# A change to a kernel

A Trainium2 kernel in Tile. Each change is traced through the code before it is run; then its result is given, and at the end why.

## The inputs

From the reference program:

~~~python
D_MODEL = 1024
BATCH = 1
SEQ = 512
DEPTH = 2
N_EVEN = (DEPTH + 1) // 2
N_ODD = DEPTH // 2
D_FF = 2816
POOL_WINDOWS = (2, 4, 8, 16)
POOL_GROUPS = len(POOL_WINDOWS)
POOL_DIM = D_MODEL // 2
POOL_GROUP_DIM = POOL_DIM // POOL_GROUPS
MLA_HEADS = 8
QK_NOPE_DIM = D_MODEL // 16
QK_ROPE_DIM = D_MODEL // 32
QK_HEAD_DIM = QK_NOPE_DIM + QK_ROPE_DIM
V_HEAD_DIM = D_MODEL // 16
Q_LORA_RANK = 3 * D_MODEL // 8
KV_LORA_RANK = D_MODEL // 4
ROPE_THETA = 10000.0
Q_BLOCK = 128
MIX_IN_EVEN = POOL_DIM + Q_LORA_RANK + KV_LORA_RANK + QK_ROPE_DIM
MIX_OUT_EVEN = POOL_DIM + MLA_HEADS * V_HEAD_DIM
CONV_DIM = D_MODEL
CONV_WIDTH = 3
NORM_EPS = 1e-6
DEPTH_2 = 1
MIX_WIDTH = D_MODEL
FNET_WIDTH = MIX_WIDTH // 2
FNET_GROUPS = 4
FNET_GROUP_DIM = FNET_WIDTH // FNET_GROUPS
HEAD_DIM = 64
N_Q_HEADS = (MIX_WIDTH - FNET_WIDTH) // HEAD_DIM
N_KV_HEADS = 2
GQA_GROUP = N_Q_HEADS // N_KV_HEADS
ATTN_WIDTH = N_Q_HEADS * HEAD_DIM
KV_WIDTH = N_KV_HEADS * HEAD_DIM
GRID_W = 64
def setup_inputs(seed=0):
    out = dict(first_inputs(seed))
    for name, value in second_inputs(seed + 1).items():
        if name != "x":
            out[name + "_2"] = value
    return out
def setup_inputs(seed=0):
    import zlib
    import numpy as np
    out = dict(_drawn_inputs(seed))
    spreads = {}
    factors = {'a_q_a_norm': 8.0,
     'a_kv_a_norm': 5.697,
     'a_q_head_norm': 8.0,
     'a_k_head_norm': 8.0,
     'ffn1_norm_2': 4.35,
     'mix_norm_2': 3.957,
     'fnet_b_2': 29.45,
     'q_norm_2': 8.0,
     'k_norm_2': 8.0,
     'ffn2_norm_2': 4.732}
    for name, (base, spread) in spreads.items():
        noise = np.random.default_rng([zlib.crc32(name.encode()), seed]).standard_normal(out[name].shape)
        drawn = base * np.exp(spread * noise) if base else spread * noise
        out[name] = __import__('jax').numpy.asarray(drawn.astype(out[name].dtype))
    for name, factor in factors.items():
        out[name] = (out[name] * factor).astype(out[name].dtype)
    return out
~~~

## The kernel

This version passes the check below. Parts that the changes do not touch are left out, as marked.

~~~python
import heapq
import itertools
from contextlib import ExitStack
import numpy as np
import concourse.bacc as bacc
import concourse.bass as bass
import concourse.tile as tile
from concourse import mybir
from concourse.bass_utils import run_bass_kernel_spmd
F32 = mybir.dt.float32
F32R = mybir.dt.float32r
AF = mybir.ActivationFunctionType
ALU = mybir.AluOpType
AX = mybir.AxisListType
PSUM = bass.MemoryType.PSUM
P = 128
S = 512
D = 1024
KD = D // P
EPS = 1e-6
THETA = 10000.0
NEG = -3.0e38
UNIT = 1032
V_NORM = 0
V_QA = 80
V_KVA = 83
V_QN = 85
V_KN = 86
V_QR = 87
V_QS = 88
V_KR = 89
V_PS = 90
V_CW = 94
V_FB = 118
V_Q2 = 122
V_K2 = 123
V_N = 124
T_COS, T_SIN, T_C2, T_S2, T_MASK = range(5)
WIDE = 16 + S
S_ONE = 0
S_ALL = 128
S_TWO = 192
S_FOUR = 256
S_FOLD = 320
S_BACK = 448
S_ROPE = 960
S_N = 1216
ROWS = 32
def _pack(w):
    k, m = w.shape
    return w.reshape(k // P, P, m // P, P).transpose(2, 1, 0, 3).reshape(m // P, P, k)
def _cols(v):
    return v.reshape(-1, P).T
def _ffn(gate, up, down):
    f = gate.shape[1]
    nf = f // P
    full = nf * P
    gu = np.stack([_pack(gate[:, :full]), _pack(up[:, :full])], 1)
    out = {"gu": gu}
    if f > full:
        mixed = np.concatenate([gate[:, full:], up[:, full:]], 1)
        out["gx"] = _pack(mixed)[0]
        down = np.concatenate([down, down[full:]], 0)
    out["wd"] = _pack(down)
    return out
def _halves(w):
    return np.stack(
        [_pack(w[h * 512 : h * 512 + 512]).reshape(4, 2, P, 512).transpose(0, 2, 1, 3).reshape(4, P, 1024) for h in range(2)]
    )
def _swap(a):
    n = a.shape[-1] // 2
    return np.concatenate([a[..., n:], a[..., :n]], -1)
def _constants():
# ... lines 74 to 81 left out
    row, col = np.repeat(np.arange(8, dtype=f32), 64), np.tile(np.arange(64, dtype=f32), 8)
# ... lines 83 to 98 left out
    s[:64, S_FOLD : S_FOLD + P] = np.tile(np.eye(32, dtype=f32), (2, 4))
# ... lines 100 to 107 left out
    dch = (np.concatenate([np.cos(ch), np.sin(ch)], 1) / 256.0).astype(f32)
# ... lines 109 to 111 left out
def layout(i):
# ... lines 113 to 121 left out
    v[:, V_QN], v[:, V_KN] = np.tile(qh[:64], 2), np.tile(kh[:64], 2)
    v[:, V_QR], v[:, V_QS] = np.tile(qh[64:], 4), np.tile(_swap(qh[64:]), 4)
    v[:, V_KR] = np.tile(np.concatenate([kh[64:], _swap(kh[64:])]), 2)
# ... lines 125 to 153 left out
    w = i["w_in_2"]
    o["b_in"] = _pack(np.concatenate([w[:, 1024:1280], w[:, 512:1024], w[:, :512]], 1))
    o["b_fw"] = i["fnet_w_2"].transpose(1, 0, 2).reshape(P, 512)
    o["b_out"] = _halves(i["w_out_2"])
    return {k: np.ascontiguousarray(a) for k, a in o.items()}
class Net:
    def __init__(self, tc, ctx, t, out, dbg=None):
        self.tc, self.nc, self.t, self.out, self.dbg = tc, tc.nc, t, out, dbg or {}
        nc = self.nc
        self.cp = ctx.enter_context(tc.tile_pool(name="cp", bufs=1))
        self.raws = ctx.enter_context(tc.tile_pool(name="raws", bufs=3))
        self.wts = ctx.enter_context(tc.tile_pool(name="wts", bufs=4))
        self.slabs = ctx.enter_context(tc.tile_pool(name="slabs", bufs=64))
        self.tiny = ctx.enter_context(tc.tile_pool(name="tiny", bufs=8))
        self.ps = ctx.enter_context(tc.tile_pool(name="ps", bufs=8, space=PSUM))
        self.x = [self.cp.tile([P, S], F32, tag=f"x{k}", name=f"x{k}") for k in range(KD)]
        self.vec = self.cp.tile([P, V_N], F32, tag="vec", name="vec")
        self.pe, self.queue, self.count = 0.0, [], itertools.count()
        self.order, self.raw, self.ready, self.loaded, self.used = [], [], [], 0, 0
        self.eps = self.cp.tile([P, 1], F32, tag="eps", name="eps")
        nc.vector.memset(self.eps, EPS)
    def mm(self, out, w, x, start, stop):
        self.nc.tensor.matmul(out, w, x, start=start, stop=stop)
        self.pe += x.free_size() / 2400.0
    def after(self, us, f):
        heapq.heappush(self.queue, (self.pe + us, next(self.count), f))
    def tick(self, everything=False):
        while self.queue and (everything or self.queue[0][0] <= self.pe):
            heapq.heappop(self.queue)[-1]()
    def wide(self, dt=F32, name="s"):
        return self.slabs.tile([P, WIDE], dt, tag="s", name=name)
    def slab(self, dt=F32, name="s"):
        return self.wide(dt, name)[:, :S]
    def bank(self, name="b"):
        return self.ps.tile([P, S], F32, tag="b", name=name)[:, :]
    def table(self, k):
        o = self.slab(name="table")
        self.nc.sync.dma_start(o, self.t["tables"][k])
        return o
    def v(self, i, a=0, b=P):
        return self.vec[a:b, i : i + 1]
    def order_ffn(self, name):
        gu, nk = self.t[name + "gu"], self.t[name + "wd"].shape[2] // P
        keys = [(name + "gu", f, e) for f in range(gu.shape[0]) for e in range(2)]
        keys += [(name + "gx",)] * (name + "gx" in self.t)
        return keys + [(name + "wd", d, slice(None), slice(k * P, min(k + 8, nk) * P)) for d in range(KD) for k in range(0, nk, 8)]
    def order_a(self):
        keys = [("a_in", m) for m in range(7)] + [("a_kup",), ("a_in", 7)]
        keys += [("a_in", 8), ("a_qup", 4), ("a_qup", 6), ("a_in", 9), ("a_qup", 5), ("a_qup", 7)]
        keys += [("a_vup",)] + [("a_qup", m) for m in range(4)] + [("a_pool",)]
        return keys + [("a_out", h, u) for h in range(2) for u in range(4)]
    def order_b(self):
        keys = [("b_in", m) for m in range(6)] + [("b_fw",), ("dch",)]
        keys += [("b_in", m) for m in range(6, 10)] + [("dsq", 0), ("dsq", 1)]
        return keys + [("b_out", h, u) for h in range(2) for u in range(4)]
    def order_c(self):
        return [("c_in", c, e) for c in range(8) for e in range(3)] + [("c_out", m) for m in range(KD)]
    def load(self):
        if len(self.order) > self.loaded:
            key = self.order[self.loaded]
            src = self.t[key[0]][key[1:]] if key[1:] else self.t[key[0]]
            r = self.raws.tile([P, UNIT], F32, tag="r", name="r")
            self.nc.sync.dma_start(r[:, : src.shape[-1]], src)
            self.raw.append((r, src.shape[-1]))
            self.loaded += 1
    def prepare(self):
        if self.raw:
            r, n = self.raw.pop(0)
            w = self.wts.tile([P, 2, UNIT], F32R, tag="w", name="w")
            self.nc.scalar.activation(w[:, 0, :n], r[:, :n], AF.Copy)
            self.nc.vector.tensor_tensor(w[:, 1, :n], r[:, :n], w[:, 0, :n].bitcast(F32), op=ALU.subtract)
            self.ready.append(w)
            self.load()
    def weight(self, key):
        assert key == self.order[self.used], (key, self.order[self.used])
        self.used += 1
        self.top_up()
        return self.ready.pop(0)
    def top_up(self):
        while self.raw and len(self.ready) < 3:
            self.prepare()
    def parts(self, src, hi, lo, scale=None):
        if scale is None:
            self.nc.scalar.activation(hi, src, AF.Copy)
            self.nc.vector.tensor_tensor(lo, src, hi.bitcast(F32), op=ALU.subtract)
        else:
            self.nc.scalar.activation(hi, src, AF.Copy, scale=scale)
            self.nc.vector.scalar_tensor_tensor(lo, src, scale, hi.bitcast(F32), op0=ALU.mult, op1=ALU.subtract)
    def split(self, src, scale=None):
        hi, lo = self.slab(F32R, "hi"), self.slab(F32R, "lo")
        self.parts(src, hi[:, :], lo[:, :], scale)
        return hi, lo
    def mm3(self, out, w, col, x, first, last):
        a, b = w[:, 0, col : col + P], w[:, 1, col : col + P]
        self.mm(out, a, x[0], first, False)
        self.mm(out, a, x[1], False, False)
        self.mm(out, b, x[0], False, last)
    def linear(self, src, xs):
        w = self.weight(src)
        p = self.bank()
        for k, x in enumerate(xs):
            self.mm3(p, w, k * P, x, k == 0, k == len(xs) - 1)
            self.tick()
        return p
    def rsqrt(self, m, n):
        nc = self.nc
        s, y, a, t, r = (self.slab(name=k) for k in ("rs", "ry", "ra", "rt", "rr"))
        nc.scalar.activation(s, m, AF.Sqrt, bias=self.eps, scale=1.0 / n)
        nc.vector.tensor_scalar(a, m, -0.5 / n, -0.5 * EPS, op0=ALU.mult, op1=ALU.add)
        nc.vector.reciprocal(y, s)
        nc.vector.tensor_tensor(t, y, y, op=ALU.mult)
        nc.vector.tensor_tensor(t, t, a, op=ALU.mult)
        nc.vector.scalar_tensor_tensor(r, t, 1.5, y, op0=ALU.add, op1=ALU.mult)
        return r
    def begin_norm(self, n):
        self.gain, self.acc, self.xg = V_NORM + 8 * n, None, []
    def x_ready(self, k, operand=True):
        if operand:
            self.xg.append(self.split(self.x[k], self.v(self.gain + k)))
        self.x_square(k)
    def x_square(self, k):
        nc, x = self.nc, self.x[k]
        if self.acc is None:
            self.acc = self.slab(name="acc")
            nc.scalar.activation(self.acc, x, AF.Square)
        else:
            q = self.slab(name="sq")
            nc.scalar.activation(q, x, AF.Square)
            nc.gpsimd.tensor_tensor(self.acc, self.acc, q, op=ALU.add)
    def end_norm(self):
        self.tick(True)
        self.acc = self.split(self.acc)
        p = self.bank("tot")
        for e in range(2):
            self.mm(p, self.sel[:, S_ONE : S_ONE + P], self.acc[e], e == 0, e == 1)
        return self.rsqrt(p, D)
    def debug(self, name):
        if name in self.dbg:
            for k in range(KD):
                self.nc.sync.dma_start(self.dbg[name][k], self.x[k])
    def ffn(self, name, norm, last=False):
        nc, t = self.nc, self.t
        nf = t[name + "gu"].shape[0]
        xg = self.xg
        r = None
        hs = []
        for f in range(nf):
            pg = self.linear((name + "gu", f, 0), xg)
            if r is None:
                r = self.end_norm()
            pu = self.linear((name + "gu", f, 1), xg)
            hs.append(self.split(self.gated(pg, pu, r, 0, P)))
        tail = None
        if name + "gx" in t:
            p = self.linear((name + "gx",), xg)
            h = self.gated(p, p, r, 64, 64)
            tail = self.slab(F32R, "tail")
            self.parts(h[:64, :], tail[:64, :], tail[64:, :])
        self.begin_norm(norm)
        nk = nf + (tail is not None)
        for d in range(KD):
            p = self.bank()
            for k0 in range(0, nk, 8):
                n = min(8, nk - k0)
                w = self.weight((name + "wd", d, slice(None), slice(k0 * P, (k0 + n) * P)))
                for k in range(k0, k0 + n):
                    if k < nf:
                        self.mm3(p, w, (k - k0) * P, hs[k], k == 0, k == nk - 1)
                    else:
                        for part in range(2):
                            nc.tensor.matmul(p, w[:, part, (k - k0) * P : (k - k0 + 1) * P], tail, start=False, stop=part == 1)
            nc.vector.scalar_tensor_tensor(self.x[d], p, 0.5, self.x[d], op0=ALU.mult, op1=ALU.add)
            self.x_ready(d, not last)
    def gated(self, pg, pu, r, up, rows):
        nc = self.nc
        a, s, u, h = (self.slab(name=k) for k in "asuh")
        nc.vector.tensor_tensor(a[:rows], pg[:rows], r[:rows], op=ALU.mult)
        nc.scalar.activation(s[:rows], a[:rows], AF.Silu)
        nc.gpsimd.tensor_tensor(u[:rows], s[:rows], r[:rows], op=ALU.mult)
        nc.vector.tensor_tensor(h[:rows], pu[up : up + rows], u[:rows], op=ALU.mult)
        return h
    def out_units(self, src, xs, last):
        for u in range(4):
            held = []
            for j in range(2):
                def unit(u=u, j=j, held=held):
                    if j == 0:
                        held.append(self.weight(src + (u,)))
                    m = 2 * u + j
                    p = self.bank()
                    for k in range(4):
                        self.mm3(p, held[0], (4 * j + k) * P, xs[k], k == 0, k == 3)
                    self.nc.vector.tensor_tensor(self.x[m], p, self.x[m], op=ALU.add)
                    if last:
                        self.x_ready(m)
                yield unit
    def constants(self):
        nc, t = self.nc, self.t
        self.ident = self.cp.tile([P, P], F32, tag="id", name="ident")
        self.cnt = self.cp.tile([P, 64], F32, tag="cnt", name="cnt")
        nc.sync.dma_start(self.ident, t["ident"])
        nc.sync.dma_start(self.cnt, t["cnt"])
    def selectors(self):
        nc, t = self.nc, self.t
        self.sel = self.cp.tile([P, S_N], F32R, tag="sel", name="sel")
        for a in range(0, S_N, S):
            b = min(S_N, a + S)
            r = self.slab(name="sels")
            nc.sync.dma_start(r[:, : b - a], t["sels"][:, a:b])
            nc.vector.tensor_copy(self.sel[:, a:b], r[:, : b - a])
    def squares(self, acc, src):
        q = self.slab(name="sq")
        self.nc.scalar.activation(q, src, AF.Square)
        if acc is None:
            return q
        self.nc.gpsimd.tensor_tensor(acc, acc, q, op=ALU.add)
        return acc
    def stat(self, p, src, sel, row, first=False, last=False):
        w = self.sel[:, sel + 31 - row : sel + 31 - row + ROWS]
        for e in range(2):
            self.mm(p[:ROWS], w, src[e], first and e == 0, last and e == 1)
    def by_token(self, p, then):
        nc = self.nc
        z = self.slab(name="rows")
        nc.scalar.activation(z[:ROWS], p[:ROWS], AF.Copy)
        def turn():
            q = self.bank("tok")
            for j in range(4):
                nc.tensor.transpose(q[:, j * ROWS : (j + 1) * ROWS], z[:ROWS, j * P : (j + 1) * P], self.ident[:ROWS, :ROWS])
            o = self.small("tok")
            nc.vector.tensor_copy(o, q[:, : 4 * ROWS].rearrange("p (j e) -> p j e", j=4))
            then(o)
        self.after(1.5, turn)
    def small(self, name):
        return self.tiny.tile([P, 4, ROWS], F32, tag="tok", name=name, bufs=12)
    def small_rsqrt(self, v, n):
        nc = self.nc
        s, y, a, r = (self.small(k)[:, :, :n] for k in ("s", "y", "a", "r"))
        v = v[:, :, :n]
        nc.scalar.activation(s, v, AF.Sqrt)
        nc.vector.reciprocal(y, s)
        nc.vector.scalar_tensor_tensor(a, y, -0.5, y, op0=ALU.mult, op1=ALU.mult)
        nc.vector.tensor_tensor(a, a, v, op=ALU.mult)
        nc.vector.scalar_tensor_tensor(r, a, 1.5, y, op0=ALU.add, op1=ALU.mult)
        return r
    def mean(self, out, src, n):
        self.nc.vector.tensor_scalar(out, src, 1.0 / n, EPS, op0=ALU.mult, op1=ALU.add)
    def to_rows(self, src, n, then):
        def turn():
            p = self.bank("rows")
            for j in range(4):
                self.nc.tensor.transpose(p[:n, j * P : (j + 1) * P], src[:, j, :n], self.ident)
            hi, lo = self.slab(F32R, "rhi"), self.slab(F32R, "rlo")
            self.parts(p[:n], hi[:n], lo[:n])
            then((hi[:n], lo[:n]))
        self.after(2.0, turn)
    def spread(self, rows, col):
        p = self.bank("spread")
        n = rows[0].shape[0]
        for e in range(2):
            self.mm(p, self.sel[:n, col : col + P], rows[e], e == 0, e == 1)
        return p
    def exponents(self, es, ps, mx, scale):
        nc, n = self.nc, len(ps)
        nb, sm, ri = (self.tiny.tile([P, 4], F32, tag=k, name=k, bufs=3) for k in ("nb", "sm", "ri"))
        nc.vector.scalar_tensor_tensor(nb[:, :n], mx[:, :n], -1.0, scale, op0=ALU.mult, op1=ALU.mult)
        def rest():
            for i in range(n):
                nc.scalar.activation(es[i], ps[i], AF.Exp, bias=nb[:, i : i + 1], scale=scale[:, i : i + 1], accum_out=sm[:, i : i + 1])
            nc.vector.reciprocal(ri[:, :n], sm[:, :n])
            for i in range(n):
                nc.gpsimd.tensor_scalar(es[i], es[i], ri[:, i : i + 1], 1.0, op0=ALU.mult, op1=ALU.mult)
        return rest
    def pipeline(self, n, scores, values, transposes, between):
        for u in range(n + 2):
            exponents = scores(u) if u < n else None
            fold = values(u - 2) if u > 1 else None
            evacuate = transposes(u - 1) if 0 < u <= n else None
            self.top_up()
            for f in (exponents, fold, evacuate):
                if f:
                    f()
            between(u)
            self.tick()
    def fold_heads(self, p, o, row):
        nc = self.nc
        t = self.slab(name="fold")
        nc.scalar.activation(t[:64], p[64:], AF.Copy)
        nc.vector.tensor_tensor(o[row : row + 64], p[:64], t[:64], op=ALU.add)
    def mixer_a(self, norm):
        nc, t = self.nc, self.t
        xg = self.xg
        cos, sin = self.table(T_COS), self.table(T_SIN)
        gk = self.tiny.tile([P, 1], F32, tag="gk", name="gk", bufs=1)
# ... lines 448 to 455 left out
        p1 = self.bank("stat")
# ... lines 457 to 467 left out
        def fold_rotary():
            p = self.bank("fold")
            for e in range(2):
                self.mm(p, self.sel[:64, S_FOLD : S_FOLD + P], krot[e][:64], e == 0, e == 1)
            nc.scalar.activation(kz, p, AF.Copy)
        self.after(5.0, fold_rotary)
        for m in range(3):
            p = self.linear(("a_in", 3 + m), xg)
            qx.append(self.split(p, self.v(V_QA + m)))
            sq = self.squares(sq, p)
        g = self.tiny.tile([P, 4, 8], F32, tag="g", name="g", bufs=1)
        def latent_factors(tok):
            m0, f = self.small("m0"), self.small("f")
            self.mean(m0[:, :, :1], tok[:, :, :1], D)
            rt = self.small_rsqrt(m0, 1)
            nc.vector.tensor_tensor(f[:, :, :1], rt, rt, op=ALU.mult)
            nc.vector.tensor_tensor(f[:, :, 1:4], tok[:, :, 1:4], f[:, :, :1].to_broadcast([P, 4, 3]), op=ALU.mult)
            self.mean(m0[:, :, :1], f[:, :, 1:2], 256)
            self.mean(m0[:, :, 1:2], f[:, :, 2:3], 384)
            y = self.small_rsqrt(m0, 2)
            nc.vector.tensor_tensor(g[:, :, :2], y, rt.to_broadcast([P, 4, 2]), op=ALU.mult)
            nc.vector.tensor_copy(g[:, :, 2:3], rt)
            nc.vector.tensor_copy(g[:, :, 3:4], f[:, :, 3:4])
            nc.vector.tensor_tensor(g[:, :, 4:6], g[:, :, :2], g[:, :, :2], op=ALU.mult)
        def sum_queries():
            self.stat(p1, self.split(sq), S_ALL, 2, last=True)
            self.by_token(p1, latent_factors)
        self.after(4.0, sum_queries)
        us = [None] * 4
        def u_tile(g):
            p = self.linear(("a_in", 6 + g), xg)
            u = self.wide(name="u")
            nc.gpsimd.memset(u[:, :16], 0.0)
            nc.vector.tensor_tensor(u[:, 16:], p, r, op=ALU.mult)
            s = u
            for e in range(g + 1):
                h = 1 << e
                n = self.wide(name="w")
                a = 2 * h - 1
                nc.gpsimd.tensor_tensor(n[:, a:], s[:, a:], s[:, a - h : 16 + S - h], op=ALU.add)
                s = n
            def means():
                o = self.slab(name="pooled")
                nc.vector.scalar_tensor_tensor(o[:, 16:], s[:, 32:], 0.5 ** (g + 1), u[:, 32:], op0=ALU.mult, op1=ALU.subtract)
                c = self.tiny.tile([P, 16], F32, tag="c16", name="c16", bufs=2)
                nc.vector.tensor_tensor(c, s[:, 16:32], self.cnt[:, 16 * g : 16 * g + 16], op=ALU.mult)
                nc.vector.tensor_tensor(o[:, :16], c, u[:, 16:32], op=ALU.subtract)
                us[g] = self.split(o)
            self.after(2.0 + 1.3 * (g + 1), means)
        u_tile(0)
        w = self.weight(("a_kup",))
        pk, pq = self.bank("pk"), self.bank("pq")
        kraw, rows = [], []
        for m in range(4):
# ... lines 522 to 527 left out
            z = self.slab(name="kraw")
            nc.scalar.activation(z, p, AF.Copy, scale=gk)
            kraw.append(z)
            self.stat_later(pk, self.squares(None, p), S_TWO, 2 * m, first=m == 0, last=m == 3)
        def key_factors(tok):
            v, fk = self.small("v"), self.small("fk")
            nc.vector.tensor_tensor(v[:, :, :8], tok[:, :, :8], g[:, :, 4:5].to_broadcast([P, 4, 8]), op=ALU.mult)
            nc.vector.tensor_tensor(v[:, :, :8], v[:, :, :8], g[:, :, 3:4].to_broadcast([P, 4, 8]), op=ALU.add)
            self.mean(v[:, :, :8], v[:, :, :8], 96)
            y = self.small_rsqrt(v, 8)
            nc.vector.tensor_tensor(fk[:, :, :8], y, g[:, :, :1].to_broadcast([P, 4, 8]), op=ALU.mult)
            nc.vector.tensor_tensor(fk[:, :, 8:16], y, g[:, :, 2:3].to_broadcast([P, 4, 8]), op=ALU.mult)
            self.to_rows(fk, 16, rows.append)
        self.after(4.0, lambda: self.by_token(pk, key_factors))
        rotary = []
        for u in range(2):
            u_tile(2 + u)
            a, b = self.slab(name="qa"), self.slab(name="qb")
            p = self.linear(("a_qup", 4 + u), qx)
            nc.vector.scalar_tensor_tensor(a, p, self.v(V_QR), cos, op0=ALU.mult, op1=ALU.mult)
            self.stat_later(pq, self.squares(None, p), S_FOUR, 4 * u, first=u == 0)
            p = self.linear(("a_qup", 6 + u), qx)
            nc.vector.scalar_tensor_tensor(b, p, self.v(V_QS), sin, op0=ALU.mult, op1=ALU.mult)
            nc.gpsimd.tensor_tensor(a, a, b, op=ALU.add)
            self.after(2.5, lambda a=a, u=u: rotary.append(self.split(a)))
        qs = [(self.slab(F32R, "qhi"), self.slab(F32R, "qlo")) for _ in range(8)]
        ks = [(self.slab(F32R, "khi"), self.slab(F32R, "klo")) for _ in range(8)]
        def rotary_keys(u):
            p = self.spread(rows[0], S_ROPE + P * u)
            z = self.slab(name="kt")
            nc.vector.tensor_tensor(z, p, kz, op=ALU.mult)
            self.to_heads(ks[4 * u : 4 * u + 4], self.split(z))
        def plain_keys(m):
            p = self.spread(rows[0], S_BACK + P * m)
            nc.vector.tensor_tensor(p, p, kraw[m], op=ALU.mult)
            for e in range(2):
                hi, lo = ks[2 * m + e]
                self.parts(p[64 * e : 64 * e + 64], hi[:64], lo[:64])
        wv = self.weight(("a_vup",))
        vv = []
        def values_of(j):
            p = self.bank()
            for k in range(2):
                a, b = (kv[k][e][:, j * P : (j + 1) * P] for e in range(2))
                c, d = wv[:, 0, k * S : (k + 1) * S], wv[:, 1, k * S : (k + 1) * S]
                self.mm(p, a, c, k == 0, False)
                self.mm(p, b, c, False, False)
                self.mm(p, a, d, False, k == 1)
            self.tick()
            pair = []
            for n in range(2):
                o = self.slab(F32R, "vv")
                o3 = o.rearrange("p (h e) -> p h e", h=4)
                p3 = p[:, 256 * n : 256 * n + 256].rearrange("p (h e) -> p h e", h=4)
                self.parts(p3, o3[:, :, :64], o3[:, :, 64:], g[:, j, :1])
                pair.append(o)
            vv.append(pair)
        for m in range(4):
            p = self.linear(("a_qup", m), qx)
            for e in range(2):
                hi, lo = qs[2 * m + e]
                self.parts(p[64 * e : 64 * e + 64], hi[:64], lo[:64])
            self.stat_later(pq, self.squares(None, p), S_TWO, 2 * m, last=m == 3)
            if m == 1:
                for u in range(2):
                    self.to_heads(qs[4 * u : 4 * u + 4], rotary[u])
            if m == 2:
                rotary_keys(0)
            values_of(m)
        fq = self.tiny.tile([P, 4, 8], F32, tag="fq", name="fq", bufs=1)
        def query_factors(tok):
            v = self.small("v")
            nc.vector.tensor_tensor(v[:, :, :8], tok[:, :, :8], g[:, :, 5:6].to_broadcast([P, 4, 8]), op=ALU.mult)
            self.mean(v[:, :, :8], v[:, :, :8], 96)
            y = self.small_rsqrt(v, 8)
            nc.vector.scalar_tensor_tensor(fq, y, 96.0 ** -0.5, g[:, :, 1:2].to_broadcast([P, 4, 8]), op0=ALU.mult, op1=ALU.mult)
        self.after(2.0, lambda: self.by_token(pq, query_factors))
        plain_keys(0)
        mask = self.table(T_MASK)
        w = self.weight(("a_pool",))
        pooled = []
        for n in range(4):
            p = self.bank()
            self.mm3(p, w, n * P, us[n], True, True)
            self.tick()
            pooled.append(self.split(p, self.v(V_PS + n)))
        plain_keys(1)
        self.tick(True)
        heads, es, pts = [], {}, {}
        def scores(h):
# ... lines 618 to 620 left out
            for i in range(4):
                c = max((i + 1) * P, 256)
                ps.append(self.bank("sc"))
                p = ps[i][:, :c]
                a, b = (qs[h][e][:96, i * P : (i + 1) * P] for e in range(2))
                self.mm(p, a, ks[h][0][:96, :c], True, False)
                self.mm(p, b, ks[h][0][:96, :c], False, False)
                self.mm(p, a, ks[h][1][:96, :c], False, True)
            ps = [p[:, : (i + 1) * P] for i, p in enumerate(ps)]
            mx = self.tiny.tile([P, 4], F32, tag="mx", name="mx", bufs=3)
# ... lines 631 to 633 left out
        def transposes(h):
            pt = [(self.slab(F32R, "pth"), self.slab(F32R, "ptl")) for _ in range(3)]
            pts[h] = pt
            for e in range(2):
                nc.gpsimd.memset(pt[2][e][:, 256:384].bitcast(F32), 0.0)
            ps = []
            for j in range(4):
                if j < 3:
                    ps.append(self.bank("pt"))
                o = 384 if j == 3 else 0
                for i in range(j, 4):
                    nc.tensor.transpose(ps[-1][:, o + (i - j) * P : o + (i - j + 1) * P], es[h][i][:, j * P : (j + 1) * P], self.ident)
            def evacuate():
                for j in range(4):
                    o = 384 if j == 3 else 0
                    n = (4 - j) * P
                    hi, lo = (x[:, o : o + n] for x in pt[min(j, 2)])
                    self.parts(ps[min(j, 2)][:, o : o + n], hi, lo)
            return evacuate
        def values(h):
            if h % 2 == 0:
                heads.append(self.slab(name="heads"))
            p = self.bank("pv")
            for j in range(4):
                for e in range(2):
                    x = pts[h][min(j, 2)][e]
                    x = (x[:, :512], x[:, :384], x[:, :256], x[:, 256:512])[j]
                    self.mm(p[:, S - x.shape[1] :], vv[j][h // 4][:, (h % 4) * P : (h % 4 + 1) * P], x, j == 0 and e == 0, j == 3 and e == 1)
            return lambda p=p, o=heads[-1]: self.fold_heads(p, o, 64 * (h % 2))
        fill = list(self.out_units(("a_out", 0), pooled, False))
        def between(h):
            if h in (1, 3):
                plain_keys((h + 3) // 2)
            if h == 0:
                rotary_keys(1)
            if h > 0 and fill:
                fill.pop(0)()
        self.pipeline(8, scores, values, transposes, between)
        for f in fill:
            f()
        self.begin_norm(norm)
        for f in self.out_units(("a_out", 1), [self.split(o) for o in heads], True):
            f()
    def stat_later(self, p, src, sel, row, wait=0.0, **flags):
        def go():
            hi, lo = self.slab(F32R, "hi"), self.slab(F32R, "lo")
            self.nc.scalar.activation(hi, src, AF.Copy)
            self.nc.gpsimd.tensor_tensor(lo, src, hi.bitcast(F32), op=ALU.subtract)
            self.after(3.0, lambda: self.stat(p, (hi, lo), sel, row, **flags))
        if wait:
            self.after(wait, go)
        else:
            go()
    def to_heads(self, heads, src):
        for b, head in enumerate(heads):
            for e in range(2):
                self.nc.sync.dma_start(head[e][64:96].bitcast(F32), src[e][32 * b : 32 * b + 32].bitcast(F32))
    def mixer_c(self, norm):
        nc, t = self.nc, self.t
        xg = self.xg
        r = None
        ys = []
        for c in range(8):
            pc = self.linear(("c_in", c, 0), xg)
            if r is None:
                r = self.end_norm()
            ph = self.linear(("c_in", c, 1), xg)
            pb = self.linear(("c_in", c, 2), xg)
            a, u, y, b = (self.slab(name=k) for k in "auyb")
            nc.vector.tensor_tensor(a, pc, r, op=ALU.mult)
            nc.gpsimd.tensor_tensor(a, a, r, op=ALU.mult)
            nc.vector.tensor_tensor(u, ph, a, op=ALU.mult)
            nc.vector.tensor_scalar(y, u, self.v(V_CW + 16 + c), None, op0=ALU.mult)
            for j in (1, 2):
                nc.vector.scalar_tensor_tensor(y[:, j:], u[:, : S - j], self.v(V_CW + 8 * (2 - j) + c), y[:, j:], op0=ALU.mult, op1=ALU.add)
            nc.gpsimd.tensor_tensor(y, y, r, op=ALU.mult)
            nc.vector.tensor_tensor(b, pb, y, op=ALU.mult)
            ys.append(self.split(b))
        self.begin_norm(norm)
        for m in range(KD):
            p = self.linear(("c_out", m), ys)
            nc.vector.tensor_tensor(self.x[m], p, self.x[m], op=ALU.add)
            self.x_ready(m)
    def mixer_b(self, norm):
        nc, t = self.nc, self.t
        xg = self.xg
        cos, sin = self.table(T_C2), self.table(T_S2)
        swap = list(range(16, 32)) + list(range(16))
        def rotary(p, gain, then=None):
            z, a, b = (self.slab(name=k) for k in "zab")
            nc.scalar.activation(z, p, AF.Copy, scale=self.v(gain))
            nc.vector.stream_shuffle(b, z, swap)
            nc.gpsimd.tensor_tensor(b, b, sin, op=ALU.mult)
            nc.vector.tensor_tensor(a, z, cos, op=ALU.mult)
            def end():
                nc.vector.tensor_tensor(a, a, b, op=ALU.add)
                if then:
                    then(a)
            self.after(3.0, end)
            return a
        p1, pq = self.bank("stat"), self.bank("pq")
        p = self.linear(("b_in", 0), xg)
        self.tick(True)
        self.after(2.0, lambda acc=self.split(self.acc): self.stat(p1, acc, S_ALL, 0, first=True))
        self.stat_later(p1, self.squares(None, p), S_TWO, 1, last=True)
        kz = rotary(p, V_K2)
        p = self.linear(("b_in", 1), xg)
        vz = self.slab(name="v")
        nc.scalar.activation(vz, p, AF.Copy)
        rt = self.tiny.tile([P, 4, 2], F32, tag="rt", name="rt", bufs=1)
        kd = [[self.slab(F32R, "kd") for _ in range(2)] for _ in range(2)]
        def key_factors(tok):
            m0, f, fk = self.small("m0"), self.small("f"), self.small("fk")
            self.mean(m0[:, :, :1], tok[:, :, :1], D)
            y = self.small_rsqrt(m0, 1)
            nc.vector.tensor_copy(rt[:, :, :1], y)
            nc.vector.tensor_tensor(rt[:, :, 1:], y, y, op=ALU.mult)
            nc.vector.tensor_tensor(f[:, :, :2], tok[:, :, 1:3], rt[:, :, 1:].to_broadcast([P, 4, 2]), op=ALU.mult)
            self.mean(f[:, :, :2], f[:, :, :2], 64)
            y = self.small_rsqrt(f, 2)
            nc.vector.tensor_tensor(fk[:, :, :2], y, rt[:, :, :1].to_broadcast([P, 4, 2]), op=ALU.mult)
            self.to_rows(fk, 2, lambda rows: self.after(1.5, lambda: keys(rows)))
        def keys(rows):
            p = self.spread(rows, S_BACK)
            nc.vector.tensor_tensor(kz, p, kz, op=ALU.mult)
            khl = self.split(kz)
            for g in range(2):
                for e in range(2):
                    for a in (0, 64):
                        nc.sync.dma_start(kd[g][e][a : a + 64].bitcast(F32), khl[e][64 * g : 64 * g + 64].bitcast(F32))
        self.after(1.0, lambda: self.by_token(p1, key_factors))
        qs = []
        def queries(z):
            for e in range(2):
                o = self.slab(F32R, "qs")
                a, b = 64 * e, 64 - 64 * e
                self.parts(z[a : a + 64], o[a : a + 64], o[b : b + 64])
                qs.append(o)
        for m in range(4):
            p = self.linear(("b_in", 2 + m), xg)
            self.stat_later(pq, self.squares(None, p), S_TWO, 2 * m, first=m == 0, last=m == 3)
            rotary(p, V_Q2, queries)
        fq = self.tiny.tile([P, 4, 8], F32, tag="fq", name="fq", bufs=1)
        def query_factors(tok):
            v = self.small("v")
            nc.vector.tensor_tensor(v[:, :, :8], tok[:, :, :8], rt[:, :, 1:].to_broadcast([P, 4, 8]), op=ALU.mult)
            self.mean(v[:, :, :8], v[:, :, :8], 64)
            y = self.small_rsqrt(v, 8)
            nc.vector.scalar_tensor_tensor(fq, y, 0.125, rt[:, :, :1].to_broadcast([P, 4, 8]), op0=ALU.mult, op1=ALU.mult)
        self.after(3.0, lambda: self.by_token(pq, query_factors))
        fs = []
        def f_tile(g):
            fs.append(self.split(self.linear(("b_in", 6 + g), xg)))
        chan = []
        w = self.weight(("b_fw",))
        c = self.weight(("dch",))
        for _ in range(2):
            chan.append((self.slab(F32R, "ch"), self.slab(F32R, "cl")))
        for k in range(2):
            p = self.bank()
            a, b = c[:, 0, k * P : (k + 1) * P], c[:, 1, k * P : (k + 1) * P]
            self.mm(p, a, w[:, 0, :S], True, False)
            self.mm(p, a, w[:, 1, :S], False, False)
            self.mm(p, b, w[:, 0, :S], False, True)
            for u in range(2):
                src = p[:, 256 * u : 256 * u + 256].rearrange("p (g e) -> p g e", g=2)
                hi, lo = (chan[u][e].rearrange("p (g c e) -> p g c e", g=2, c=2)[:, :, k] for e in range(2))
                self.parts(src, hi, lo)
        vv = [self.slab(F32R, "vv") for _ in range(2)]
        def turn_values():
            p = self.bank("tr")
            for j in range(4):
                nc.tensor.transpose(p[:, j * P : (j + 1) * P], vz[:, j * P : (j + 1) * P], self.ident)
            p3 = p.rearrange("p (j e) -> p j e", j=4)
            nc.vector.tensor_tensor(p3, p3, rt[:, :, :1].to_broadcast([P, 4, P]), op=ALU.mult)
            for g in range(2):
                o = vv[g].rearrange("p (j e) -> p j e", j=4)
                self.parts(p3[:, :, 64 * g : 64 * g + 64], o[:, :, :64], o[:, :, 64:])
        self.after(3.0, turn_values)
        for n in range(3):
            f_tile(n)
        self.tick(True)
        es, pts = {}, {}
        heads, pv = [], []
        def scores(u):
            h, ps = u // 2, []
            for i in (u % 2 * 2, u % 2 * 2 + 1):
                p = self.bank("sc")
                for e in range(2):
                    self.mm(p, qs[h][:, i * P : (i + 1) * P], kd[h // 4][e], e == 0, e == 1)
                ps.append(p)
            mx = self.tiny.tile([P, 4], F32, tag="mx", name="mx", bufs=3)
            for n, p in enumerate(ps):
                nc.vector.tensor_reduce(mx[:, n : n + 1], p, AX.X, ALU.max)
            es[u] = [self.slab(name="e") for _ in range(2)]
            return self.exponents(es[u], ps, mx, fq[:, u % 2 * 2 : u % 2 * 2 + 2, h])
        def transposes(u):
            ps = []
            for g in range(2):
                ps.append(self.bank("pt"))
                for n in range(4):
                    j, i = 2 * g + n // 2, n % 2
                    nc.tensor.transpose(ps[g][:, n * P : (n + 1) * P], es[u][i][:, j * P : (j + 1) * P], self.ident)
            def evacuate():
                pts[u] = [self.split(p) for p in ps]
            return evacuate
        def values(u):
            h, c = u // 2, u % 2 * 256
            if u % 4 == 0:
                heads.append(self.slab(name="heads"))
            if u % 2 == 0:
                pv.append(self.bank("pv"))
            p = pv[-1][:, c : c + 256]
            for j in range(4):
                for e in range(2):
                    self.mm(p, vv[h // 4][:, j * P : (j + 1) * P], pts[u][j // 2][e][:, j % 2 * 256 : j % 2 * 256 + 256], j == 0 and e == 0, j == 3 and e == 1)
            if u % 2:
                return lambda p=pv[-1], o=heads[-1]: self.fold_heads(p, o, 64 * (h % 2))
        seq, four, held = [], [], []
        def channels(g):
            out = []
            for u in range(2):
                p = self.bank()
                hi, lo = self.slab(F32R, "fh"), self.slab(F32R, "fl")
                for e in range(2):
                    j = 2 * u + e
                    o = slice(256 * e, 256 * e + 256)
                    a, b = (fs[g][n][:, j * P : (j + 1) * P] for n in range(2))
                    c, d = (chan[g // 2][n][:, 256 * (g % 2) : 256 * (g % 2) + 256] for n in range(2))
                    self.mm(p[:, o], a, c, True, False)
                    self.mm(p[:, o], b, c, False, False)
                    self.mm(p[:, o], a, d, False, True)
                for e in range(2):
                    o = slice(256 * e, 256 * e + 256)
                    self.parts(p[:, o], hi[:, o], lo[:, o], rt[:, 2 * u + e, :1])
                out.append((hi, lo))
            seq.append(out)
        def tokens(k, g):
            if g == 0:
                held.append(self.weight(("dsq", k)))
            w = held[k]
            p = self.bank()
            o = p[:, :258]
            for j in range(4):
                a, b = (seq[g][j // 2][n][:, 256 * (j % 2) + P * k : 256 * (j % 2) + P * (k + 1)] for n in range(2))
                c, d = (w[:, n, 258 * j : 258 * j + 258] for n in range(2))
                self.mm(o, a, c, j == 0, False)
                self.mm(o, b, c, False, False)
                self.mm(o, a, d, False, j == 3)
            if k == 0:
                e = self.slab(name="even")
                nc.scalar.activation(e[:, :257], p[:, :257], AF.Identity, bias=self.v(V_FB + g))
                four.append(e)
            else:
                y = self.slab(name="four")
                e = four[g]
                nc.vector.tensor_tensor(y[:, :257], e[:, :257], p[:, :257], op=ALU.subtract)
                nc.vector.tensor_tensor(y[:, 257:], e[:, 255:0:-1], p[:, 255:0:-1], op=ALU.add)
                four[g] = self.split(y)
        fill = [(24, lambda: f_tile(3))]
        fill += [(6, lambda g=g: channels(g)) for g in range(4)]
        fill += [(6, lambda k=k, g=g: tokens(k, g)) for k in range(2) for g in range(4)]
        fill += [(12, f) for f in self.out_units(("b_out", 0), four, False)]
        total, done = sum(n for n, _ in fill), [0]
        def between(u):
            while fill and done[0] + fill[0][0] / 2 <= total * (u + 1.5) / 17.5:
                n, f = fill.pop(0)
                f()
                done[0] += n
        self.pipeline(16, scores, values, transposes, between)
        for _, f in fill:
            f()
        self.begin_norm(norm)
        for f in self.out_units(("b_out", 1), [self.split(o) for o in heads], True):
            f()
    def final(self):
        r = self.end_norm()
        for k in range(KD):
            nc = self.nc
            nc.vector.scalar_tensor_tensor(self.x[k], self.x[k], self.v(self.gain + k), r, op0=ALU.mult, op1=ALU.mult)
            nc.sync.dma_start(self.out[k], self.x[k])
    def start(self, norm):
# ... lines 916 to 922 left out
        for k in range(KD):
            self.xg.append(self.split(self.x[k], self.v(self.gain + k)))
            if k == 1:
                self.prepare()
        for k in range(KD):
            self.after(0.6 * k, lambda k=k: self.x_square(k))
        self.selectors()
        self.constants()
# ... lines 931 to 952 left out
def program(tc, t, out, dbg=None):
    with ExitStack() as ctx:
        net = Net(tc, ctx, t, out, dbg)
        with tc.manual_schedule():
            net.run()
def kernel(**inputs):
    arrays = layout({k: np.asarray(a) for k, a in inputs.items()})
    nc = bacc.Bacc("TRN2", target_bir_lowering=False, num_devices=1)
    t = {k: nc.dram_tensor(k, a.shape, F32, kind="ExternalInput").ap() for k, a in arrays.items()}
    out = nc.dram_tensor("out", (KD, P, S), F32, kind="ExternalOutput").ap()
    with tile.TileContext(nc) as tc:
        program(tc, t, out)
    r = run_bass_kernel_spmd(nc, [arrays], core_ids=[0])
    return np.ascontiguousarray(r.results[0]["out"].reshape(D, S).T).reshape(1, S, D)
~~~

## The check

Each version is built for the chip and then run in the instruction-level simulator with its race detector on. The run must end, and the outputs must be finite and agree with the reference within bounds. A version can fail by a data race, a semaphore race, a deadlock, NaN or inf, wrong values, a read of memory that it has not written, or a refusal by the build. The simulator fills memory that was never written with NaN and refuses most reads of bytes that still belong to an earlier tile. Tile gives a tile its slot at its first write; tiles of one tag take their slots in the order in which the code first writes them, while other ready work may be reordered; a deadlock over slots is found when the kernel is built.

## Change 1, to the kernel above

~~~diff
--- before.py
+++ after.py
@@ -203,7 +203,7 @@
         keys += [("a_vup",)] + [("a_qup", m) for m in range(4)] + [("a_pool",)]
         return keys + [("a_out", h, u) for h in range(2) for u in range(4)]
     def order_b(self):
-        keys = [("b_in", m) for m in range(6)] + [("b_fw",), ("dch",)]
+        keys = [("b_in", m) for m in (0, 2, 3, 4, 5, 1)] + [("b_fw",), ("dch",)]
         keys += [("b_in", m) for m in range(6, 10)] + [("dsq", 0), ("dsq", 1)]
         return keys + [("b_out", h, u) for h in range(2) for u in range(4)]
     def order_c(self):
@@ -239,6 +239,23 @@
         else:
             self.nc.scalar.activation(hi, src, AF.Copy, scale=scale)
             self.nc.vector.scalar_tensor_tensor(lo, src, scale, hi.bitcast(F32), op0=ALU.mult, op1=ALU.subtract)
+    def all_parts(self, pairs, scale=None):
+        nc = self.nc
+        for src, hi, _ in pairs:
+            if scale is None:
+                nc.scalar.activation(hi, src, AF.Copy)
+            else:
+                nc.scalar.activation(hi, src, AF.Copy, scale=scale)
+        for src, hi, lo in pairs:
+            if scale is None:
+                nc.vector.tensor_tensor(lo, src, hi.bitcast(F32), op=ALU.subtract)
+            else:
+                nc.vector.scalar_tensor_tensor(lo, src, scale, hi.bitcast(F32), op0=ALU.mult, op1=ALU.subtract)
+    def soft_split(self, src):
+        hi, lo = self.slab(F32R, "hi"), self.slab(F32R, "lo")
+        self.nc.scalar.activation(hi, src, AF.Copy)
+        self.nc.gpsimd.tensor_tensor(lo, src, hi.bitcast(F32), op=ALU.subtract)
+        return hi, lo
     def split(self, src, scale=None):
         hi, lo = self.slab(F32R, "hi"), self.slab(F32R, "lo")
         self.parts(src, hi[:, :], lo[:, :], scale)
@@ -560,9 +577,7 @@
         def plain_keys(m):
             p = self.spread(rows[0], S_BACK + P * m)
             nc.vector.tensor_tensor(p, p, kraw[m], op=ALU.mult)
-            for e in range(2):
-                hi, lo = ks[2 * m + e]
-                self.parts(p[64 * e : 64 * e + 64], hi[:64], lo[:64])
+            self.all_parts([(p[64 * e : 64 * e + 64], *(x[:64] for x in ks[2 * m + e])) for e in range(2)])
         wv = self.weight(("a_vup",))
         vv = []
         def values_of(j):
@@ -574,20 +589,18 @@
                 self.mm(p, b, c, False, False)
                 self.mm(p, a, d, False, k == 1)
             self.tick()
-            pair = []
+            pair = [self.slab(F32R, "vv") for _ in range(2)]
+            both = []
             for n in range(2):
-                o = self.slab(F32R, "vv")
-                o3 = o.rearrange("p (h e) -> p h e", h=4)
+                o3 = pair[n].rearrange("p (h e) -> p h e", h=4)
                 p3 = p[:, 256 * n : 256 * n + 256].rearrange("p (h e) -> p h e", h=4)
-                self.parts(p3, o3[:, :, :64], o3[:, :, 64:], g[:, j, :1])
-                pair.append(o)
+                both.append((p3, o3[:, :, :64], o3[:, :, 64:]))
+            self.all_parts(both, g[:, j, :1])
             vv.append(pair)
         for m in range(4):
             p = self.linear(("a_qup", m), qx)
-            for e in range(2):
-                hi, lo = qs[2 * m + e]
-                self.parts(p[64 * e : 64 * e + 64], hi[:64], lo[:64])
             self.stat_later(pq, self.squares(None, p), S_TWO, 2 * m, last=m == 3)
+            self.all_parts([(p[64 * e : 64 * e + 64], *(x[:64] for x in qs[2 * m + e])) for e in range(2)])
             if m == 1:
                 for u in range(2):
                     self.to_heads(qs[4 * u : 4 * u + 4], rotary[u])
@@ -676,10 +689,8 @@
             f()
     def stat_later(self, p, src, sel, row, wait=0.0, **flags):
         def go():
-            hi, lo = self.slab(F32R, "hi"), self.slab(F32R, "lo")
-            self.nc.scalar.activation(hi, src, AF.Copy)
-            self.nc.gpsimd.tensor_tensor(lo, src, hi.bitcast(F32), op=ALU.subtract)
-            self.after(3.0, lambda: self.stat(p, (hi, lo), sel, row, **flags))
+            parts = self.soft_split(src)
+            self.after(3.0, lambda: self.stat(p, parts, sel, row, **flags))
         if wait:
             self.after(wait, go)
         else:
@@ -737,9 +748,6 @@
         self.after(2.0, lambda acc=self.split(self.acc): self.stat(p1, acc, S_ALL, 0, first=True))
         self.stat_later(p1, self.squares(None, p), S_TWO, 1, last=True)
         kz = rotary(p, V_K2)
-        p = self.linear(("b_in", 1), xg)
-        vz = self.slab(name="v")
-        nc.scalar.activation(vz, p, AF.Copy)
         rt = self.tiny.tile([P, 4, 2], F32, tag="rt", name="rt", bufs=1)
         kd = [[self.slab(F32R, "kd") for _ in range(2)] for _ in range(2)]
         def key_factors(tok):
@@ -761,7 +769,7 @@
                 for e in range(2):
                     for a in (0, 64):
                         nc.sync.dma_start(kd[g][e][a : a + 64].bitcast(F32), khl[e][64 * g : 64 * g + 64].bitcast(F32))
-        self.after(1.0, lambda: self.by_token(p1, key_factors))
+        self.after(7.0, lambda: self.by_token(p1, key_factors))
         qs = []
         def queries(z):
             for e in range(2):
@@ -784,6 +792,9 @@
         fs = []
         def f_tile(g):
             fs.append(self.split(self.linear(("b_in", 6 + g), xg)))
+        p = self.linear(("b_in", 1), xg)
+        vz = self.slab(name="v")
+        nc.scalar.activation(vz, p, AF.Copy)
         chan = []
         w = self.weight(("b_fw",))
         c = self.weight(("dch",))
@@ -806,12 +817,13 @@
                 nc.tensor.transpose(p[:, j * P : (j + 1) * P], vz[:, j * P : (j + 1) * P], self.ident)
             p3 = p.rearrange("p (j e) -> p j e", j=4)
             nc.vector.tensor_tensor(p3, p3, rt[:, :, :1].to_broadcast([P, 4, P]), op=ALU.mult)
+            both = []
             for g in range(2):
                 o = vv[g].rearrange("p (j e) -> p j e", j=4)
-                self.parts(p3[:, :, 64 * g : 64 * g + 64], o[:, :, :64], o[:, :, 64:])
+                both.append((p3[:, :, 64 * g : 64 * g + 64], o[:, :, :64], o[:, :, 64:]))
+            self.all_parts(both)
         self.after(3.0, turn_values)
-        for n in range(3):
-            f_tile(n)
+        f_tile(0)
         self.tick(True)
         es, pts = {}, {}
         heads, pv = [], []
@@ -854,7 +866,6 @@
             out = []
             for u in range(2):
                 p = self.bank()
-                hi, lo = self.slab(F32R, "fh"), self.slab(F32R, "fl")
                 for e in range(2):
                     j = 2 * u + e
                     o = slice(256 * e, 256 * e + 256)
@@ -863,10 +874,10 @@
                     self.mm(p[:, o], a, c, True, False)
                     self.mm(p[:, o], b, c, False, False)
                     self.mm(p[:, o], a, d, False, True)
-                for e in range(2):
-                    o = slice(256 * e, 256 * e + 256)
-                    self.parts(p[:, o], hi[:, o], lo[:, o], rt[:, 2 * u + e, :1])
-                out.append((hi, lo))
+                z = self.slab(name="z")
+                f = rt[:, 2 * u : 2 * u + 2, :1].to_broadcast([P, 2, 256])
+                nc.vector.tensor_tensor(z.rearrange("p (j e) -> p j e", j=2), p.rearrange("p (j e) -> p j e", j=2), f, op=ALU.mult)
+                out.append(self.soft_split(z))
             seq.append(out)
         def tokens(k, g):
             if g == 0:
@@ -890,8 +901,11 @@
                 nc.vector.tensor_tensor(y[:, :257], e[:, :257], p[:, :257], op=ALU.subtract)
                 nc.vector.tensor_tensor(y[:, 257:], e[:, 255:0:-1], p[:, 255:0:-1], op=ALU.add)
                 four[g] = self.split(y)
-        fill = [(24, lambda: f_tile(3))]
-        fill += [(6, lambda g=g: channels(g)) for g in range(4)]
+        fill = []
+        for g in range(4):
+            if g < 3:
+                fill.append((24, lambda g=g: f_tile(g + 1)))
+            fill.append((6, lambda g=g: channels(g)))
         fill += [(6, lambda k=k, g=g: tokens(k, g)) for k in range(2) for g in range(4)]
         fill += [(12, f) for f in self.out_units(("b_out", 0), four, False)]
         total, done = sum(n for n, _ in fill), [0]
~~~

### Trace

1. Hunks in order.
- `order_b`: key order becomes b_in 0,2,3,4,5,1, then b_fw, dch, b_in 6..9, dsq.
- `all_parts`, `soft_split`: new helpers. The first issues every ScalarE copy, then every VectorE subtraction. The second allocates two "s" slabs and subtracts on GpSimd.
- `plain_keys`, `values_of`, the `a_qup` loop: use `all_parts`; `stat_later` moves ahead of the query parts.
- `stat_later`: uses `soft_split`.
- `mixer_b`: b_in 1 and `vz` move after the query loop; the delay on `by_token(p1, ...)` goes from 1.0 to 7.0.
- `turn_values`: `all_parts`. Only `f_tile(0)` stays before the pipeline.
- `channels`: one VectorE multiply into slab `z`, then `soft_split`.
- `fill`: `f_tile(1..3)` alternate with `channels`.

2. Weight order. `weight` asserts `key == self.order[self.used]`. Calls in `mixer_b` are b_in 0; then `linear(("b_in", 2 + m), xg)` for m=0..3, giving 2,3,4,5; then b_in 1; then b_fw and dch; then `f_tile(0)`, which is b_in 6. The fill gives f_tile(1), channels(0), f_tile(2), channels(1), f_tile(3), channels(2), channels(3). `channels` takes no weight, so 7, 8, 9 follow, then dsq 0, dsq 1, b_out. This equals the new list entry by entry.

3. Weight slots: four of tag "w". `top_up` stops at three ready. With b_fw held, `weight(("dch",))` fills ready to three, making four tiles. The next fill comes at `f_tile(0)`, after the channel matmuls, which are the last readers of b_fw and dch. For dsq 0 held across four `tokens` calls, one held plus three ready is again four. No fifth live tile appears.

4. Does `by_token(p1, ...)` still follow both statistics? Let pe0 be the time after b_in 0 and `tick(True)`. The first stat is queued at pe0+2.0 and the second at pe0+3.0 through `stat_later`. `by_token` is now at pe0+7.0. Nothing between registrations advances `self.pe`, since the linear that stood there is removed. The heap pops 2.0, 3.0, 7.0 in that order. One linear is 24 matmuls of 512/2400 us, about 5.12 us, so `by_token` runs in the second query linear and its `turn` 1.5 later.

5. Readers of `rt`. `key_factors` writes both columns at about pe0+8.5. The query loop ends past pe0+20, and `by_token(pq, query_factors)` is queued 3.0 beyond that. `turn_values` comes later still, and `channels` runs only after `self.tick(True)`. Every read of `rt` follows its write in the code.

6. `kz` and `kd`. The rotary `end` is at pe0+3.0. `keys` runs after `to_rows` 2.0 and another 1.5, near pe0+12. It reads the completed `kz`. `tick(True)` before the pipeline drains anything left, so the `kd` DMAs are in the code before `scores(0)`.

7. `vz`. Could a deferred function touch it before it is written? Only `turn_values` reads it, and it is registered after `nc.scalar.activation(vz, p, AF.Copy)`. The name is bound before the closure can run. `f_tile` is only defined, not called, above the moved lines.

8. `pq` order. For m=3 the `stat_later` entry is put at X+3.0, and `by_token(pq, ...)` is also at X+3.0 with a higher count. The tuple comparison pops the stat first. The m=0 stat, carrying `first`, comes first too.

9. `channels` numbers. Bank `p` holds two groups, columns 0..255 and 256..511, run one after the other. The Trainium skill's PSUM page says that a `first_mm` clears bits over the bank, not data, so the second group's start leaves the finished first sums intact. `f` is `rt[:, 2u:2u+2, :1]` broadcast to [128,2,256], so column 256e+c is scaled by token chunk j=2u+e. The removed lines used `rt[:, 2 * u + e, :1]` for the same columns. `z` gets all 512 columns, and `tokens` reads `256 * (j % 2) + P * k`, the same layout.

10. Engine legality. The multiply has one PSUM input `p` and one SBUF input, with SBUF output: VectorE may take one PSUM tensor. `soft_split` puts its source on GpSimd, which the PSUM page bars from PSUM. Its sources are `z`, a slab, and in `stat_later` the result of `squares`, also a slab. Both are SBUF. The `all_parts` subtractions that read PSUM stay on VectorE.

11. `all_parts` coverage. In `values_of`, each `pair[n]` gets hi columns :64 and lo columns 64: of each 128 block, as before, with scale `g[:, j, :1]`. In `plain_keys` and the query loop, e=0,1 take partitions 0..63 and 64..127 of `p` into `[:64]` of two heads. The unpacked tuple is (src, hi, lo). In `turn_values` both halves of each `vv[g]` are written. The hi copy precedes its subtraction in every pair, and Tile orders that read after the write. `to_heads` at m==1 writes rows 64..95, disjoint from the moved rows.

12. Fill schedule. The total is 72+24+48+96=240, and the bound is 13.71*(u+1.5). At u=0, f1 runs (12 ≤ 20.6); c0 needs 27, no. u=1: c0 (27 ≤ 34.3). u=2: f2 (42 ≤ 48). u=3: c1. u=4: f3 (72 ≤ 75.4). u=5: c2. u=6: c3 and the first tokens. Last, u=17: bound 253.7, and by then the list is empty. `channels(g)` finds `fs[g]` present each time; `tokens(0,0)` runs with `seq` at four entries.

13. Slabs: does `xg` living until u=4 overrun 64? At f3: xg 16, kd 4, qs 6, vv 2, chan 4, fs 4, seq 8, heads 1, es 2, pts 4, which is 51. Within u=4, before retirements, es and pts add up to six, with a few temporaries. At u=0 the count is near 42. The sum stays below 64, with later releases all earlier in the code than the needing write. `mixer_a` gains no slab: the pair was two before.

14. Banks: eight. Pipeline peak is two "sc", one "pv", two "pt" and one fill bank, six. In the prefix: p1, pq, one linear, and a "tok", "rows" or "spread" bank. `p1` is held about 1 us longer only. No cycle over banks forms.

15. Forecast. No fault was found. The riskiest accesses are the `rt` reads after the reorder, closed by `self.after(7.0, lambda: self.by_token(p1, key_factors))` sitting above 3.0 and by `self.tick(True)`; next is slab pressure, closed by the count of 51. The version is expected to pass.

Verdict before the run: it passes the check (chance of passing: 92 in 100).

### Result

The version passed the check.

## Why change 1 passed

A near version read memory that it had not written, or went out of bounds:

~~~text
RuntimeError: Attempt to read data for psum tensor stat_14925 (id: 423) accessed memory that's potentially conflicting with
  - b_14387 (line 188, 
~~~

From that version to this one:

~~~diff
--- before.py
+++ after.py
@@ -770,5 +770,5 @@
                     for a in (0, 64):
                         nc.sync.dma_start(kd[g][e][a : a + 64].bitcast(F32), khl[e][64 * g : 64 * g + 64].bitcast(F32))
-        self.after(1.0, lambda: self.by_token(p1, key_factors))
+        self.after(7.0, lambda: self.by_token(p1, key_factors))
         qs = []
         def queries(z):
~~~

The place most easily broken is the bank `p1` ("stat"). It is first written, by the deferred `self.stat(p1, acc, S_ALL, 0, first=True)`, when the tick heap reaches it: due 2.0 after b_in 0. The second stat is due at 3.0 and `by_token`, which reads `p[:ROWS]`, must come after both.

The change removes the b_in 1 linear that stood between these registrations. That linear advanced `self.pe` by 24 × 512/2400 = 5.12 and ticked, so in the old code both stats had been issued before `by_token` was queued. Now `self.pe` does not move between them, so the heap orders them by delay alone. With `after(7.0, ...)` the order is 2.0, 3.0, 7.0.

The near version kept `after(1.0, ...)`. There `by_token` pops first and copies a bank that no matmul has yet written; its bytes still belong to an earlier tile. The message says just that: a read of psum tensor stat conflicts with `b_14387`. The pair is named only as far as the message is printed; that the reader is `nc.scalar.activation(z[:ROWS], p[:ROWS], AF.Copy)` is likely. The deciding rule, that the simulator refuses most reads of bytes that still belong to an earlier tile, comes from the check's description; the order comes from the code.

On a chip. No chip run of this version is shown, and a pass in the simulator leaves that open.

The trace in hindsight. Step 4 decided it: it saw the removed linear and the order 2.0, 3.0, 7.0. The result confirms that order.

Two numbers of step 12 recount correctly: at u=2 the test is 24+6+12=42 ≤ 48.0, and at u=17 the bound is 240×18.5/17.5=253.7.

Step 13's "chan 4" at f3 is too high: `channels(0)` and `channels(1)` have by then read `chan[0]` for the last time, so two of those slabs are needed and the sum is 49; the step's conclusion stands.

Step 14's "`p1` is held about 1 us longer only" overstates it: in the old code the two stats ran inside the b_in 1 linear and their four matmuls also advanced `self.pe`, by 4 × 512/2400 = 0.85, so `by_token` was due 5.12+0.85+1.0=6.97 after b_in 0, now 7.0. The first stat, its first write, is unchanged at 2.0 or the next tick, so the step's conclusion stands.

Steps 13 and 14 were estimates of live slabs and banks; the pass settles that doubt for the build.

To carry over. When a change removes work that advanced the clock of a deferred-call queue, recompute the due times of every call registered around it, and check that each reader still pops after the first write of its tile.
